# A change to a kernel

A Trainium2 kernel in raw Bass. Each change is traced through the code before it is run; then its result is given, and at the end why.

## The inputs

From the reference program:

~~~python
D_MODEL = 1024
BATCH = 1
SEQ = 256
DEPTH = 2
N_MIXERS = 4
ALPHA = (2.0 * DEPTH) ** 0.25
BETA = (8.0 * DEPTH) ** -0.25
LN_EPS = 1e-5
NEG_INF = -1e30
TINY = 1e-30
ROPE_THETA = 10000.0
MLSTM_HEADS = 8
MLSTM_QK_DIM = D_MODEL // MLSTM_HEADS // 2
MLSTM_V_DIM = D_MODEL // MLSTM_HEADS
MLSTM_CONV = 4
MLSTM_CHUNK = 64
NSA_HEADS = 16
NSA_KV_HEADS = 4
NSA_HEAD_DIM = D_MODEL // NSA_HEADS
CMP_STRIDE = 16
CMP_BLK = 2 * CMP_STRIDE
SEL_BLK = 64
N_SEL = 16
NSA_WINDOW = 512
NSA_QB = 32
FORCE_SCORE = 1e4
DIL_HEADS = 16
DIL_HEAD_DIM = D_MODEL // DIL_HEADS
DIL_GROUPS = ((128, 1), (512, 4), (2048, 16))
POOL_WINDOWS = (2, 4, 8, 16)
POOL_GROUP = D_MODEL // len(POOL_WINDOWS)
N_EXPERTS = 64
TOP_K = 8
N_EXPERT_GROUPS = 8
TOPK_GROUPS = 4
EXPERT_FF = 256
SHARED_FF = 256
ROUTED_SCALE = 2.5
ROW_BLK = 128
PLE_DIM = 256
kernel_name = "hybrid_mlstm_nsa_dilated_pool_moe"
~~~

The reference program's inputs, by name, type and shape:

~~~text
x: float32 [1, 256, 1024]
p: float32 [2, 1, 256, 256]
ln_g: float32 [2, 2, 1024]
ln_b: float32 [2, 2, 1024]
mlstm_w_in: float32 [1, 1024, 3088]
mlstm_conv: float32 [1, 4, 1024]
mlstm_ig_bias: float32 [1, 8]
mlstm_fg_bias: float32 [1, 8]
mlstm_norm_g: float32 [1, 1024]
mlstm_w_out: float32 [1, 1024, 1024]
nsa_w_in: float32 [1, 1024, 2608]
nsa_cmp_pos_k: float32 [1, 32, 64]
nsa_cmp_pos_v: float32 [1, 32, 64]
nsa_cmp_wk: float32 [1, 32, 64, 64]
nsa_cmp_wv: float32 [1, 32, 64, 64]
nsa_w_out: float32 [1, 1024, 1024]
dil_w_in: float32 [0, 1024, 7168]
dil_w_out: float32 [0, 1024, 1024]
pool_w: float32 [0, 4, 256, 256]
pool_scale: float32 [0, 1024]
router_w: float32 [2, 1024, 64]
router_bias: float32 [2, 64]
exp_w_gate: float32 [2, 64, 1024, 256]
exp_w_up: float32 [2, 64, 1024, 256]
exp_w_down: float32 [2, 64, 256, 1024]
sh_w_gate: float32 [2, 1024, 256]
sh_w_up: float32 [2, 1024, 256]
sh_w_down: float32 [2, 256, 1024]
ple_w: float32 [2, 256, 1024]
ple_gate_w: float32 [2, 1024, 1024]
~~~

## The kernel

This version passes the check below. Parts that the changes do not touch are left out, as marked.

~~~python
from contextlib import ExitStack
import numpy as np
# ... lines 3 to 8 stand in the diff
P = 128
D = 1024
T = 256
NT = T // P
KD = D // P
DEPTH = 2
# ... lines 15 to 17 left out
MH, MDK, MDV, MCONV = 8, 64, 128, 4
NH, NG, NDH = 16, 4, 64
NJ = NH // NG
CSTR, CBLK = 16, 32
NCMP = T // CSTR - 1
NE, TOPK, NEG, TOPG, FF = 64, 8, 8, 4, 256
SCALE_R = 2.5
PLE = 256
# ... lines 26 to 34 stand in the diff
    heads = [("S", 0)]
    for h in range(MH):
        heads += ([("S", h + 1)] if h + 1 < MH else []) + [("num", h)]
# ... lines 38 to 40 left out
def nsa_groups():
    units = []
    for u in range(NUNIT + 1):
        units += ([("US", u)] if u < NUNIT else []) + ([("UT", u - 1)] if u else [])
    return ([("x1T", g) for g in range(4)] + ["g", "pos"]
            + ["q0", "q1", "rq0", "q2", "rq1", "q3", "rq2", "kc", "rq3", "vc", "ks", "vs", "rks", "kw", "vw", "rkw"]
# ... lines 47 to 53 stand in the diff
for _layer, _mixer in enumerate((mlstm_groups(), nsa_groups())):
    _before, _after = tail_groups(_layer)
    for _g in [(_layer, g) for g in _mixer] + _before:
# ... lines 57 to 60 left out
    for _g in _after:
# ... lines 62 to 64 left out
LOOP_PIECES = 3 * EPB
PIECE_LOOP, PIECE_MIX, PIECE_OUT, PIECE_SH, PIECE_PLE = [], [], [], [], []
_n = 0
for _layer in range(DEPTH):
# ... lines 69 to 75 left out
    _n += LOOP_PIECES * N_BODIES
    PIECE_PLE.append(_n)
    _n += 5
# ... lines 79 to 85 stand in the diff
for _layer in range(DEPTH):
    _names = ([("qk", g) for g in range(4)] + [("v", g) for g in range(4)] + [("o", g) for g in range(4)] if _layer == 0
              else ["q0", "q1", "q2", "q3", "kc", "vc", "ks", "vs", "kw", "vw"])
    for _j, _g in enumerate(_names):
        USED[PIECE_MIX[_layer] + _j] = ("bank", AT[(_layer, _g)])
    for _j in range(4):
        _rows += 1
        USED[PIECE_OUT[_layer] + _j] = ("rows", _rows)
    USED[PIECE_SH[_layer]] = ("bank", AT[(_layer, "sh_gate")])
    USED[PIECE_SH[_layer] + 1] = ("bank", AT[(_layer, "sh_up")])
    _rows += 1
    USED[PIECE_SH[_layer] + 2] = ("rows", _rows)
# ... lines 98 to 108 stand in the diff
    USED[PIECE_PLE[_layer] + 4] = ("bank", AT[(_layer, ("pg", 3))])
CONST_COLS = {}
def constants():
    parts = []
    def add(name, a):
        a = np.asarray(a, np.float32).reshape(P, -1)
        at = sum(x.shape[1] for x in parts)
        CONST_COLS[name] = (at, at + a.shape[1])
        parts.append(a)
    idx = np.arange(P)
# ... lines 119 to 133 left out
    half = NDH // 2
# ... lines 135 to 143 left out
    add("cos_c", cos)
    add("sin_c", sin)
    t = idx[:, None, None] + P * np.arange(NT)[None, :, None]
# ... lines 147 to 152 stand in the diff
class Chain:
    def __init__(self, eng, semaphore):
        self.eng, self.sem, self.n = eng, semaphore, {}
    def step(self, ins, semaphore=None):
        s = semaphore or self.sem
        self.n[str(s)] = n = self.n.get(str(s), 0) + 1
        ins.then_inc(s, 1)
        self.eng.wait_ge(s, n)
# ... lines 161 to 168 stand in the diff
                sems[name] = ctx.enter_context(nc.semaphore(name))
            return sems[name]
        ring = sb("ring", [P, RING, SLOT])
        x = sb("x", [P, NT, D])
        xT = sb("xT", [P, KD, T])
        z = sb("z", [P, NT, D])
        bufA = sb("bufA", [P, 2048])
        bufB = sb("bufB", [P, NT * MH * (MDV + 1)])
        bufC = sb("bufC", [P, 2048])
        bufD = sb("bufD", [P, 2048])
# ... lines 179 to 182 left out
        silu = sb("silu", [P, 2, 512])
        hid = sb("hid", [P, 2, 512])
        cw_b = sb("cw_b", [P, EPB, T])
# ... lines 186 to 196 stand in the diff
        rank = sb("rank", [P, NT * NEG])
        gcmp = sb("gcmp", [P, NT, NEG, NEG])
        geq = sb("geq", [P, NT, NEG, NEG])
        rsum = sb("rsum", [P, NT])
        lnst = sb("lnst", [P, NT, 2, 6])
        lnmv = sb("lnmv", [P, NT, 2])
# ... lines 203 to 209 stand in the diff
        hst = sb("hst", [P, 6])
        pos_in = sb("pos_in", [CBLK, 2, P])
# ... lines 212 to 216 left out
        cst16 = sb("cst16", [P, NT, NH])
        nden = sb("nden", [P, NT, NH])
# ... lines 219 to 225 stand in the diff
        ident = cst("ident")
        landed = [sem(f"landed{s}") for s in range(RING)]
# ... lines 228 to 234 stand in the diff
            eng.wait_ge(bank_full[AT[g] % NB_WORK], AT[g] // NB_WORK + 1)
            return work[AT[g] % NB_WORK]
        def free(ins, g):
            return ins.then_inc(bank_free[AT[g] % NB_WORK], 1)
        def wait_free(pe, g):
            if AT[g] >= NB_WORK:
                pe.wait_ge(bank_free[AT[g] % NB_WORK], AT[g] // NB_WORK)
            return work[AT[g] % NB_WORK]
        def wait_read(eng, g):
            eng.wait_ge(bank_free[AT[g] % NB_WORK], AT[g] // NB_WORK + 1)
        qk = bufA[:].rearrange("p (c t) -> p c t", c=8)
        v_aug = bufB[:].rearrange("p (t h e) -> p t h e", t=NT, h=MH)
# ... lines 247 to 252 stand in the diff
        hid_flat = hid[:].rearrange("p b c -> p (b c)")
        def decay(h):
# ... lines 255 to 274 left out
        u_p = [silu_flat[:, 0:384], silu_flat[:, 384:768]]
        u_pT = [bufD[:, 0:384], bufD[:, 384:768]]
# ... lines 277 to 282 stand in the diff
            def col(w, lo):
                return w.rearrange("(p k) n -> p k n", k=KD)[:, :, lo:lo + 256]
            def row(w, j, k=KD):
                return w.rearrange("(p k) n -> p k n", k=k)[:, 2 * j:2 * j + 2, :]
            def wait_slot(n, i=0):
# ... lines 288 to 294 stand in the diff
                wait_slot(n)
                dst = ring[:, n % RING, :].rearrange("p (k n) -> p k n", k=src.shape[1])
                sp.dma_start(dst, src).then_inc(landed[n % RING], 16)
            for layer in range(DEPTH):
                w_in = a["mlstm_w_in" if layer == 0 else "nsa_w_in"][0]
                w_out = a["mlstm_w_out" if layer == 0 else "nsa_w_out"][0]
                n0 = PIECE_MIX[layer]
                for j in range(PIECES_MIX[layer]):
                    if layer == 1 and j < 4:
                        wait_slot(n0 + j)
                        dst = ring[:, (n0 + j) % RING, :].rearrange("p (k c g n) -> p k c g n", k=KD, c=2, g=2)
                        for c in range(2):
                            for par in range(2):
                                lo = ((2 * (j // 2) + par) * NJ + (j % 2) * 2 + c) * NDH
                                src = w_in.rearrange("(p k) n -> p k n", k=KD)[:, :, lo:lo + NDH]
                                sp.dma_start(dst[:, :, c, par, :], src).then_inc(landed[(n0 + j) % RING], 16)
# ... lines 311 to 317 left out
                n0 = PIECE_LOOP[layer]
                exp_w = {k: a[n][layer] for k, n in (("g", "exp_w_gate"), ("u", "exp_w_up"), ("d", "exp_w_down"))}
                for j, (kind, e) in enumerate(BODY):
                    wait_slot(n0 + j)
                    src = exp_w[kind][e].rearrange("(p k) n -> p (k n)", p=P)
                    sp.dma_start(ring[:, (n0 + j) % RING, :], src).then_inc(landed[(n0 + j) % RING], 16)
                with sp.Fori(0, N_BODIES - 1) as i:
                    for j, (kind, e) in enumerate(BODY):
# ... lines 326 to 335 stand in the diff
        @block.gpsimd
        def _(pool):
# ... lines 338 to 345 left out
            pool.dma_start(ln_p[:, 0, :], a["mlstm_norm_g"][0].partition_broadcast(P)).then_inc(sem("ld_norm"), 16)
            for layer in range(DEPTH):
                if layer:
                    pool.wait_ge(sem("cw_ready"), layer)
                pool.dma_start(router[:], a["router_w"][layer].rearrange("(p k) n -> p k n", k=KD)).then_inc(sem("ld_router"), 16)
                pool.dma_start(rbias[:], a["router_bias"][layer].partition_broadcast(P)).then_inc(sem("ld_router"), 16)
                if layer == 1:
# ... lines 353 to 358 left out
                    for i, n in enumerate(("nsa_cmp_wk", "nsa_cmp_wv")):
                        for par in range(2):
                            dst = cmp_w[i][par * NDH:(par + 1) * NDH]
                            pool.dma_start(dst, a[n][0].rearrange("l d e -> d l e")).then_inc(sem("ld_cmpw"), 16)
                for k in range(2):
                    if layer or k:
                        pool.wait_ge(sem("ln_done"), 2 * layer + k)
                    else:
                        pool.wait_ge(sem("norm_g_used"), 1)
                    pool.dma_start(ln_p[:, 0, :], a["ln_g"][layer, k].partition_broadcast(P)).then_inc(sem("ld_ln"), 16)
                    pool.dma_start(ln_p[:, 1, :], a["ln_b"][layer, k].partition_broadcast(P)).then_inc(sem("ld_ln"), 16)
                    if k == 0:
# ... lines 371 to 386 stand in the diff
            def transposes(layer, name, src):
                for g in range(4):
# ... lines 389 to 394 left out
            def piece(n):
                pe.wait_ge(landed[n % RING], landed_value(n))
# ... lines 397 to 412 left out
            def rows_to_acc(srcT, n, j, first, last_piece):
# ... lines 414 to 419 left out
                return last.then_inc(rows_used, 1)
# ... lines 421 to 600 left out
            def tail(layer):
                pe.wait_ge(sem("ln_done"), 2 * layer + 1)
                transposes(layer, "xT", x[:])
                for g in range(4):
                    wait_read(pe, (layer, ("xT", g)))
                pe.wait_ge(sem("ld_router"), 32 * (layer + 1))
                ps = wait_free(pe, (layer, "logits"))
# ... lines 608 to 614 left out
                wait_read(pe, (layer, "sh_up"))
                pe.wait_ge(sem("acc_read"), 2 * layer + 1)
# ... lines 617 to 651 stand in the diff
                ps = wait_free(pe, (layer, "pT"))
                for k in range(2):
# ... lines 654 to 663 left out
                banks = [wait_free(pe, (layer, ("pg", q))) for q in range(4)]
                for j in range(4):
                    w = piece(n + 1 + j).rearrange("p (k c) -> p k c", k=2)
                    for i in range(2):
                        for q in range(4):
                            t, half = q // 2, q % 2
# ... lines 670 to 673 left out
                    if j < 3:
                        last.then_inc(rows_used, 1)
# ... lines 676 to 680 left out
        def _(act):
            af = nc.scalar.activation
            chain = Chain(act, sem("act_step"))
            def mlstm():
                act.wait_ge(sem("gabs"), 1)
                chain.step(af(gbuf[:, 2, :], gbuf[:, 2, :], ACT.Exp, scale=-1.0))
                af(gbuf[:, 2, :], gbuf[:, 2, :], ACT.Ln, bias=1.0).then_inc(sem("glog"), 1)
                act.wait_ge(sem("gneg"), 1)
                af(gbuf[:, 6, :], gbuf[:, 6, :], ACT.Exp).then_inc(sem("grows"), 1)
# ... lines 690 to 696 left out
                for g in range(4):
                    ps = wait_full(act, (0, ("v", g)))
                    src = ps[:, :].rearrange("p (t h e) -> p t h e", t=NT, h=2)
# ... lines 700 to 702 left out
                for g in range(4):
                    ps = wait_full(act, (0, ("o", g)))
                    src = ps[:, :].rearrange("p (t c) -> p t c", t=NT)
# ... lines 706 to 708 left out
            def norm(n):
                act.wait_ge(sem("ln_var"), n)
                af(lnmv[:, :, 1], lnmv[:, :, 1], ACT.Sqrt).then_inc(sem("ln_std"), 1)
            def nsa():
# ... lines 713 to 724 left out
                af(cs_s[:, :, :, 0:NCMP], cs_s[:, :, :, 0:NCMP], ACT.Exp, scale=NDH ** -0.5).then_inc(sem("cs_exp"), 1)
# ... lines 726 to 733 left out
                for u in range(NUNIT):
# ... lines 735 to 745 left out
                       accum_out=nden[:, 1, h:h + 1]).then_inc(sem("u_exp"), 1)
                    if u:
# ... lines 748 to 765 stand in the diff
                    free(af(sig_o[:, q // 2, (q % 2) * 512:(q % 2 + 1) * 512], ps[:, :], ACT.Sigmoid), (layer, ("pg", q)))
            mlstm()
# ... lines 768 to 773 left out
        def _(dve):
            chain = Chain(dve, sem("dve_step"))
            step = chain.step
            copy, ts, tt, stt = nc.vector.tensor_copy, nc.vector.tensor_scalar, nc.vector.tensor_tensor, nc.vector.scalar_tensor_tensor
            def copies_T(layer, name, dst):
                for g in range(4):
                    ps = wait_full(dve, (layer, (name, g)))
# ... lines 781 to 786 stand in the diff
                ts(gbuf[:, 0, :], ps[0:MH, 0:T], gbias[:, 0:1], None, ALU.add)
                free(ts(gbuf[:, 1, :], ps[0:MH, T:2 * T], gbias[:, 1:2], None, ALU.add), (0, "gates"))
                wait_read(dve, (0, "gates"))
                stt(gbuf[:, 2, :], gbuf[:, 1, :], -1.0, gbuf[:, 1, :], ALU.mult, ALU.max).then_inc(sem("gabs"), 1)
# ... lines 791 to 796 left out
                ts(gbuf[:, 5, :], gbuf[:, 5, :], -1.0, None, ALU.mult).then_inc(sem("gneg"), 1)
# ... lines 798 to 800 left out
                for g in range(4):
                    ps = wait_full(dve, (0, ("qk", g)))
                    for c in range(2):
                        ch = 2 * g + c
                        y, src = qk[:, ch, :], ps[:, c * T:(c + 1) * T]
# ... lines 806 to 844 left out
                ts(hmv[:, :, :, 1], hmv[:, :, :, 1], EPS, None, ALU.add).then_inc(sem("hvar"), 1)
# ... lines 846 to 854 left out
                step(last, sem("norm_g_used"))
                for g in range(4):
# ... lines 857 to 865 stand in the diff
                for t in range(NT):
                    for half in range(2):
# ... lines 868 to 872 left out
                ts(lnmv[:, :, 1], lnmv[:, :, 1], EPS, None, ALU.add).then_inc(sem("ln_var"), 1)
# ... lines 874 to 882 left out
                step(last, sem("ln_done"))
            def choose(layer):
                wait_read(dve, (layer, "logits"))
# ... lines 886 to 895 left out
                for t in range(NT):
                    other = g3[:, t, :].unsqueeze(1).to_broadcast([P, NEG, NEG])
                    own = g3[:, t, :].unsqueeze(2).to_broadcast([P, NEG, NEG])
# ... lines 899 to 913 left out
                step(last)
                for t in range(NT):
# ... lines 916 to 927 stand in the diff
                free(copy(posT[:].rearrange("p i l -> p (i l)"), ps[:, 0:2 * CBLK]), (1, "pos"))
                wait_read(dve, (1, "pos"))
# ... lines 930 to 940 left out
                def with_positions(i, name):
                    ps = wait_full(dve, (1, name))
                    for half in range(2):
                        for g in range(2):
                            src = ps[:, g * T:(g + 1) * T].rearrange("p (c l) -> p c l", l=CSTR)
# ... lines 946 to 959 left out
                for par in range(2):
                    rows = slice(par * NDH, (par + 1) * NDH)
# ... lines 962 to 1009 left out
                def gather_half(br, half):
# ... lines 1011 to 1013 left out
                    else:
                        dve.wait_ge(sem("u_pv"), NH * (br - 1) + 8 * (half + 1))
# ... lines 1016 to 1036 left out
                for u in range(NUNIT):
# ... lines 1038 to 1045 left out
                    ts(nmax[:, u % 2, :], nmax[:, u % 2, :], NDH ** -0.5, None, ALU.mult).then_inc(sem("u_max"), 1)
# ... lines 1047 to 1050 left out
            def tail(layer):
                copies_T(layer, "xT", xT)
                choose(layer)
# ... lines 1054 to 1083 stand in the diff
                    step(tt(z[:, t, c], sig_o[:, t, c], acc[:, t, c], ALU.mult))
                    last = tt(x[:, t, c], x[:, t, c], z[:, t, c], ALU.add)
# ... lines 1086 to 1111 left out
~~~

## The check

Each version is built for the chip and then run in the instruction-level simulator with its race detector on. The run must end, and the outputs must be finite and agree with the reference within bounds. A version can fail by a data race, a semaphore race, a deadlock, NaN or inf, wrong values, a read of memory that it has not written, or a refusal by the build. The simulator fills memory that was never written with NaN and refuses most reads of bytes that still belong to an earlier tile.

## Change 1, to the kernel above

~~~diff
--- before.py
+++ after.py
@@ -3,6 +3,8 @@
 import concourse.bass as bass
 from concourse import mybir
 F32 = mybir.dt.float32
+BF16 = mybir.dt.bfloat16
+I32 = mybir.dt.int32
 ALU = mybir.AluOpType
 ACT = mybir.ActivationFunctionType
 AX = mybir.AxisListType
@@ -26,9 +28,13 @@
 SLOT = 2048
 RING = 12
 EPB = 4
+CAP = 64
+NBLK = T // CAP
+NE_PAD = NE + 2
+MORE = 32
 NB_WORK = 4
 def tail_groups(layer):
-    before = [("xT", g) for g in range(4)] + ["logits", "sh_gate", "sh_up", "cwT"]
+    before = [("xT", g) for g in range(4)] + ["logits", "sh_gate", "sh_up", "rank", "xgL", "xgH"]
     after = [("xT2", g) for g in range(4)] + ["pT"] + [("pg", q) for q in range(4)]
     return [(layer, g) for g in before], [(layer, g) for g in after]
 def mlstm_groups():
@@ -47,7 +53,9 @@
             + ["cmp0", "cmp1", "kcrot", "vcT"] + [("cs", t, par) for t in range(NT) for par in range(2)]
             + [("pcT", 0), ("pcT", 1)] + units + [("nT", g) for g in range(4)])
 NUNIT = 2 * NH
-LOOP_GROUPS = 2 * EPB
+BODY_GROUPS = [("gu", 0), ("gu", 1), ("xgL", 1), ("xgH", 1), ("y", 0, 0), ("y", 0, 1),
+               ("gu", 2), ("gu", 3), ("y", 1, 0), ("y", 1, 1), ("xgL", 0), ("xgH", 0)]
+LOOP_GROUPS = len(BODY_GROUPS)
 N_BODIES = NE // EPB
 AT, LOOP_AT = {}, []
 _n = 0
@@ -79,7 +87,8 @@
 def landed_value(n):
     extra = sum(3 for m in range(PIECE_MIX[1], PIECE_MIX[1] + 4) if m <= n and m % RING == n % RING)
     return 16 * (n // RING + 1 + extra)
-BODY = [("g", 0), ("u", 0), ("g", 1), ("u", 1), ("d", 0), ("g", 2), ("u", 2), ("d", 1), ("g", 3), ("u", 3), ("d", 2), ("d", 3)]
+MORE_PIECE = [n + 5 for n in PIECE_PLE]
+BODY = [("g", 0), ("u", 0), ("g", 1), ("u", 1), ("d", 0), ("d", 1), ("g", 2), ("u", 2), ("g", 3), ("u", 3), ("d", 2), ("d", 3)]
 USED = {}
 _rows = 0
 ROWS_BEFORE_LOOP = []
@@ -98,11 +107,13 @@
     ROWS_BEFORE_LOOP.append(_rows)
     for _i in range(N_BODIES):
         for _j, (_kind, _e) in enumerate(BODY):
-            if _kind == "d":
+            if _kind == "d" and _e % 2 == 0:
                 _rows += 1
-                USED[PIECE_LOOP[_layer] + _i * LOOP_PIECES + _j] = ("rows", _rows)
+                _how = ("rows", _rows)
             else:
-                USED[PIECE_LOOP[_layer] + _i * LOOP_PIECES + _j] = ("bank", LOOP_AT[_layer] + _i * LOOP_GROUPS + 2 * _e + (_kind == "u"))
+                _g = ("y", _e // 2, 1) if _kind == "d" else ("gu", _e)
+                _how = ("bank", LOOP_AT[_layer] + _i * LOOP_GROUPS + BODY_GROUPS.index(_g))
+            USED[PIECE_LOOP[_layer] + _i * LOOP_PIECES + _j] = _how
     for _j in range(4):
         _rows += 1
         USED[PIECE_PLE[_layer] + _j] = ("rows", _rows)
@@ -147,6 +158,12 @@
     ok = end[None, None, :] <= t
     add("cmask_add", np.where(ok, 0.0, -BIG))
     add("cmask_mul", np.where(ok, 1.0, 0.0))
+    add("iota", np.broadcast_to(np.arange(CAP)[None, :], (P, CAP)))
+    add("earlier", idx[:, None] < idx[None, :])
+    add("ones", np.ones((P, P)))
+    b = np.arange(1, NBLK)[None, :]
+    add("blk_floor", np.broadcast_to(CAP * b, (P, NE, NBLK - 1)))
+    add("blk_id", np.broadcast_to(NBLK * np.arange(NE)[:, None] + b, (P, NE, NBLK - 1)))
     add("before", np.broadcast_to(np.arange(NEG)[None, :] < np.arange(NEG)[:, None], (P, NEG, NEG)))
     return np.concatenate(parts, 1)
 CONSTS = constants()
@@ -161,8 +178,8 @@
 def build(nc, a, out):
     ctx = ExitStack()
     with ctx:
-        def sb(name, shape):
-            return ctx.enter_context(nc.sbuf_tensor(name, shape, F32))
+        def sb(name, shape, dt=F32):
+            return ctx.enter_context(nc.sbuf_tensor(name, shape, dt))
         sems = {}
         def sem(name):
             if name not in sems:
@@ -186,11 +203,20 @@
         p_in = sb("p_in", [P, NT, PLE])
         pT = sb("pT", [P, 2, T])
         wgates = sb("wgates", [P, KD, 48])
-        cwT = sb("cwT", [NE, T])
+        onehot = sb("onehot", [P, NT, 2, CAP], BF16)
+        weighted_1h = sb("weighted_1h", [P, NT, 2, CAP])
+        scatter = sb("scatter", [P, T])
+        slot_of = sb("slot_of", [P, NT, NE_PAD])
+        more_cand = sb("more_cand", [P, NE, NBLK - 1])
+        more_f = sb("more_f", [P, MORE])
+        more_i = sb("more_i", [P, MORE], I32)
+        more_blk = sb("more_blk", [P, MORE], I32)
+        more_base = sb("more_base", [P, MORE])
+        shifted = sb("shifted", [P, NT])
         score = sb("score", [P, NT, NE])
         biased = sb("biased", [P, NT, NE])
         cand = sb("cand", [P, NT, NE])
-        cw = sb("cw", [P, NT, NE])
+        cw = sb("cw", [P, NT, NE_PAD])
         top8 = sb("top8", [P, NT, 8])
         grp8 = sb("grp8", [P, NT * NEG, 8])
         grp = sb("grp", [P, NT * NEG])
@@ -203,7 +229,6 @@
         conv_in = sb("conv_in", [32, P])
         conv_w = sb("conv_w", [P, 32])
         gbias = sb("gbias", [MH, 2])
-        gbuf = sb("gbuf", [MH, 8, T])
         gtok = sb("gtok", [P, 4, MH])
         den2 = sb("den2", [P, 2])
         hmv = sb("hmv", [P, NT, MH, 2])
@@ -219,7 +244,6 @@
         nmax = sb("nmax", [P, 2, NT])
         acc = ctx.enter_context(nc.psum_tensor("acc", [P, NT, D], F32))
         work = [ctx.enter_context(nc.psum_tensor(f"work{b}", [P, 512], F32)) for b in range(NB_WORK)]
-        cw_dram = nc.dram_tensor("cw_dram", [DEPTH, NE, T], F32, kind="Internal").ap()
         def cst(name):
             lo, hi = CONST_COLS[name]
             return const[:, lo:hi]
@@ -228,7 +252,24 @@
         rows_used = sem("rows_used")
         bank_full = [sem(f"bank_full{b}") for b in range(NB_WORK)]
         bank_free = [sem(f"bank_free{b}") for b in range(NB_WORK)]
-        ld_cwb = [sem(f"ld_cwb{e}") for e in range(EPB)]
+        loop_uses = LOOP_GROUPS // NB_WORK
+        more_landed = [[sem(f"more_landed{layer}{k}") for k in "gud"] for layer in range(DEPTH)]
+        more_done = [sem(f"more_done{layer}") for layer in range(DEPTH)]
+        more = [{n: sem(f"more_{n}{layer}") for n in ("hot", "xg", "xg_read", "gu", "silu", "hid", "y", "y_read", "own")} for layer in range(DEPTH)]
+        def loop_bank(layer, g):
+            n = LOOP_AT[layer] + BODY_GROUPS.index(g)
+            return n % NB_WORK, n // NB_WORK
+        def loop_full(eng, layer, g, i):
+            b, use = loop_bank(layer, g)
+            eng.wait_ge(bank_full[b], i * loop_uses + (use + 1))
+            return work[b]
+        def loop_wait_free(pe, layer, g, i):
+            b, use = loop_bank(layer, g)
+            pe.wait_ge(bank_free[b], i * loop_uses + use)
+            return work[b]
+        def loop_read(eng, layer, g, i, last_body=False):
+            b, use = loop_bank(layer, g)
+            eng.wait_ge(bank_free[b], i * loop_uses + (use + 1 - (loop_uses if last_body else 0)))
         def full(ins, g):
             return ins.then_inc(bank_full[AT[g] % NB_WORK], 1)
         def wait_full(eng, g):
@@ -247,6 +288,7 @@
         sig_o = bufC[:].rearrange("p (t c) -> p t c", t=NT)
         hm = bufD[:].rearrange("p (t h e) -> p t h e", t=NT, h=MH)
         hm_flat = bufD[:].rearrange("p (t c) -> p t c", t=NT)
+        gbuf = bufD[0:MH, :].rearrange("p (r t) -> p r t", r=8)
         mixT = bufA[:].rearrange("p (k t) -> p k t", k=KD)
         z_flat = z[:].rearrange("p t c -> p (t c)")
         silu_flat = silu[:].rearrange("p b c -> p (b c)")
@@ -277,6 +319,13 @@
         def head_rows(h):
             g = h // NJ
             return slice((g % 2) * NDH, (g % 2 + 1) * NDH), g // 2, (g // 2) * NJ + h % NJ
+        x_part = [bufA[:].bitcast(BF16).rearrange("p (s t d) -> p s t d", s=2, t=NT)[:, s] for s in range(2)]
+        x_part.append(bufC[:].bitcast(BF16).rearrange("p (s t d) -> p s t d", s=2, t=NT)[:, 0])
+        x_rest = bufD[:].rearrange("p (t d) -> p t d", t=NT)
+        xg = z[:, 1, :].rearrange("p (k c) -> p k c", k=KD)
+        y_sb = z[:, 0, :]
+        sil_e = [silu[:, 0, 128 * b:128 * (b + 1)] for b in range(2)]
+        hid_e = [hid[:, 0, 128 * b:128 * (b + 1)] for b in range(2)]
         block = ctx.enter_context(nc.Block())
         @block.sync
         def _(sp):
@@ -288,7 +337,7 @@
                 if n >= RING:
                     how, at = USED[n - RING]
                     if how == "rows":
-                        sp.wait_ge(rows_used, i * EPB + at)
+                        sp.wait_ge(rows_used, i * (EPB // 2) + at)
                     else:
                         sp.wait_ge(bank_full[at % NB_WORK], i * (LOOP_GROUPS // NB_WORK) + (at // NB_WORK + 1))
             def load(n, src):
@@ -326,10 +375,22 @@
                         wait_slot(n0 + LOOP_PIECES + j, i)
                         src = exp_w[kind][bass.ds(i * EPB + (EPB + e), 1)].rearrange("a (p k) n -> p (a k n)", p=P)
                         sp.dma_start(ring[:, (n0 + j) % RING, :], src).then_inc(landed[(n0 + j) % RING], 16)
+                n0 = MORE_PIECE[layer]
+                for j in range(3):
+                    wait_slot(n0 + j)
+                sp.wait_ge(more_done[layer], 1)
+                with sp.Fori(0, MORE) as m:
+                    block_id = sp.value_load(more_i[0:1, bass.ds(m, 1)], min_val=0, max_val=NE * NBLK - 1)
+                    with sp.If(block_id > 0):
+                        sp.wait_ge(more_done[layer], m + 1)
+                        for j, kind in enumerate("gud"):
+                            src = exp_w[kind][bass.ds(block_id // NBLK, 1)].rearrange("a (p k) n -> p (a k n)", p=P)
+                            sp.dma_start(ring[:, (n0 + j) % RING, :], src).then_inc(more_landed[layer][j], 16)
                 n0 = PIECE_PLE[layer]
                 load(n0, row(a["ple_w"][layer], 0, 2))
                 for j in range(4):
                     load(n0 + 1 + j, row(a["ple_gate_w"][layer], j))
+                sp.wait_ge(sem("experts_done"), layer + 1)
             sp.wait_ge(sem("ple_done"), DEPTH)
             sp.dma_start(out[0].rearrange("(t p) d -> p t d", p=P), x[:]).then_inc(sem("stored"), 16)
             sp.wait_ge(sem("stored"), 16)
@@ -371,16 +432,11 @@
                         if layer:
                             wait_read(pool, (0, "pT"))
                         pool.dma_start(p_in[:], a["p"][layer, 0].rearrange("(t p) d -> p t d", p=P)).then_inc(sem("ld_p"), 16)
-                        wait_read(pool, (layer, "cwT"))
-                        pool.dma_start(cw_dram[layer], cwT[:]).then_inc(sem("cw_stored"), 16)
-                        pool.wait_ge(sem("cw_stored"), 16 * (layer + 1))
-                        for e in range(EPB):
-                            pool.dma_start(cw_b[:, e, :], cw_dram[layer, e].partition_broadcast(P)).then_inc(ld_cwb[e], 16)
-                        with pool.Fori(0, N_BODIES - 1) as i:
-                            for e in range(EPB):
-                                pool.wait_ge(sem("hid_ready"), i * EPB + (layer * (NE + 1) + 1 + e + 1))
-                                src = cw_dram[layer][bass.ds(i * EPB + (EPB + e), 1)].rearrange("a t -> (a t)").partition_broadcast(P)
-                                pool.dma_start(cw_b[:, e, :], src).then_inc(ld_cwb[e], 16)
+                        pool.wait_ge(sem("x_part"), 3 * layer + 1)
+                        tt = nc.gpsimd.tensor_tensor
+                        tt(x_rest, x[:], x_part[0], ALU.subtract).then_inc(sem("x_rest"), 1)
+                        pool.wait_ge(sem("x_part"), 3 * layer + 2)
+                        tt(x_rest, x_rest, x_part[1], ALU.subtract).then_inc(sem("x_rest"), 1)
         @block.tensor
         def _(pe):
             mm = nc.tensor.matmul
@@ -617,35 +673,133 @@
                 hid_v = hid[:].rearrange("p b (f t) -> p b f t", f=2)
                 rows_to_acc(hid_v[:, 1], n + 2, 0, True, True)
                 pe.wait_ge(sem("cw_ready"), layer + 1)
-                ps = wait_free(pe, (layer, "cwT"))
-                for t in range(NT):
-                    last = nc.tensor.transpose(ps[0:NE, t * P:(t + 1) * P], cw[:, t, :], ident)
-                full(last, (layer, "cwT"))
-                g0, n0 = LOOP_AT[layer], PIECE_LOOP[layer]
-                uses = LOOP_GROUPS // NB_WORK
+                ps = wait_free(pe, (layer, "rank"))
+                mm(ps[:, 0:NE], cst("earlier"), cand[:, 0, :], start=True, stop=True)
+                mm(ps[:, NE:2 * NE], cst("ones"), cand[:, 0, :], start=True, stop=False)
+                mm(ps[:, NE:2 * NE], cst("earlier"), cand[:, 1, :], start=False, stop=True)
+                mm(ps[:, 2 * NE:3 * NE], cst("ones"), cand[:, 0, :], start=True, stop=False)
+                last = mm(ps[:, 2 * NE:3 * NE], cst("ones"), cand[:, 1, :], start=False, stop=True)
+                full(last, (layer, "rank"))
+                def gather(banks, n_slots):
+                    per = KD // len(banks)
+                    last = []
+                    for k in range(KD):
+                        dst = banks[k // per][:, (k % per) * n_slots:(k % per + 1) * n_slots]
+                        for s in range(3):
+                            for t in range(NT):
+                                hot = onehot[:, t].rearrange("p b c -> p (b c)")[:, 0:n_slots]
+                                ins = mm(dst, x_part[s][:, t, k::KD], hot, start=(s == 0 and t == 0), stop=(s == 2 and t == NT - 1))
+                        if k % per == per - 1:
+                            last.append(ins)
+                    return last
+                def gate_up(ps, w_gate, w_up, slots):
+                    for i, w in enumerate((w_gate, w_up)):
+                        w = w.rearrange("p (k c) -> p k c", k=KD)
+                        for c in range(2):
+                            for k in range(KD):
+                                dst = ps[:, (2 * i + c) * CAP:(2 * i + c + 1) * CAP]
+                                last = mm(dst, w[:, k, c::2], xg[:, k, slots], start=(k == 0), stop=(k == KD - 1))
+                    return last
+                def down(banks, rows, h, w):
+                    w = w.rearrange("p (k c) -> p k c", k=2)
+                    last = []
+                    for half in range(2):
+                        for k in range(2):
+                            ins = mm(banks[half][rows, :], h[:, k * CAP:(k + 1) * CAP], w[:, k, half * 512:(half + 1) * 512],
+                                     start=(k == 0), stop=(k == 1))
+                        last.append(ins)
+                    return last
+                def turn_onehot(ps, n_slots):
+                    for t in range(NT):
+                        src = weighted_1h[:, t].rearrange("p b c -> p (b c)")[:, 0:n_slots]
+                        last = nc.tensor.transpose(ps[0:n_slots, 256 + t * P:256 + (t + 1) * P], src, ident)
+                    return last
+                def scatter_add(n_slots):
+                    for t in range(NT):
+                        for half in range(2):
+                            last = mm(acc[:, t, half * 512:(half + 1) * 512], scatter[0:n_slots, t * P:(t + 1) * P],
+                                      y_sb[0:n_slots, half * 512:(half + 1) * 512], start=False, stop=True, skip_group_check=True)
+                    return last
+                pe.wait_ge(sem("x_part"), 3 * (layer + 1))
+                pe.wait_ge(sem("hot_ready"), layer * (NE // 2 + 1) + 1)
+                banks = [wait_free(pe, (layer, n)) for n in ("xgL", "xgH")]
+                for n, last in zip(("xgL", "xgH"), gather(banks, 2 * CAP)):
+                    full(last, (layer, n))
+                n0 = PIECE_LOOP[layer]
                 with pe.Fori(0, N_BODIES) as i:
-                    for j, (kind, e) in enumerate(BODY):
-                        n = n0 + j
-                        w = ring[:, n % RING, :]
+                    def loop_piece(kind, e):
+                        n = n0 + BODY.index((kind, e))
                         pe.wait_ge(landed[n % RING], i * 16 + landed_value(n))
-                        if kind == "d":
-                            wv = w.rearrange("p (k c) -> p k c", k=2)
-                            pe.wait_ge(sem("hid_ready"), i * EPB + (layer * (NE + 1) + 1 + e + 1))
-                            for k in range(2):
-                                for t in range(NT):
+                        return ring[:, n % RING, :]
+                    def loop_fills(ins, g):
+                        ins.then_inc(bank_full[loop_bank(layer, g)[0]], 1)
+                    for pair in range(2):
+                        for b in range(2):
+                            e = 2 * pair + b
+                            w = [loop_piece(k, e) for k in "gu"]
+                            ps = loop_wait_free(pe, layer, ("gu", e), i)
+                            if b == 0:
+                                if pair:
+                                    loop_read(pe, layer, ("xgL", 1), i)
+                                    loop_read(pe, layer, ("xgH", 1), i)
+                                else:
+                                    loop_read(pe, layer, ("xgL", 0), i, last_body=True)
+                                    loop_read(pe, layer, ("xgH", 0), i, last_body=True)
+                            last = gate_up(ps, w[0], w[1], slice(b * CAP, (b + 1) * CAP))
+                            if b == 0:
+                                loop_fills(last, ("gu", e))
+                                if pair:
                                     for half in range(2):
-                                        last = mm(acc[:, t, half * 512:(half + 1) * 512], hid_v[:, e % 2, k, t * P:(t + 1) * P],
-                                                  wv[:, k, half * 512:(half + 1) * 512], start=False, stop=True, skip_group_check=True)
-                            last.then_inc(rows_used, 1)
-                        else:
-                            g = g0 + 2 * e + (kind == "u")
-                            wv = w.rearrange("p (k c) -> p k c", k=KD)
-                            pe.wait_ge(bank_free[g % NB_WORK], i * uses + g // NB_WORK)
-                            ps = work[g % NB_WORK]
-                            for c in range(2):
-                                for k in range(KD):
-                                    last = mm(ps[:, c * T:(c + 1) * T], wv[:, k, c::2], xT[:, k, :], start=(k == 0), stop=(k == KD - 1))
-                            last.then_inc(bank_full[g % NB_WORK], 1)
+                                        loop_read(pe, layer, ("y", 0, half), i)
+                                    scatter_add(2 * CAP)
+                            else:
+                                pe.wait_ge(sem("weighted_ready"), i * 2 + (layer * (NE // 2 + 1) + pair + 1))
+                                loop_fills(turn_onehot(ps, 2 * CAP), ("gu", e))
+                        if pair == 0:
+                            pe.wait_ge(sem("hot_ready"), i * 2 + (layer * (NE // 2 + 1) + 2))
+                            banks = [loop_wait_free(pe, layer, (n, 1), i) for n in ("xgL", "xgH")]
+                            for n, last in zip(("xgL", "xgH"), gather(banks, 2 * CAP)):
+                                loop_fills(last, (n, 1))
+                        banks = [loop_wait_free(pe, layer, ("y", pair, half), i) for half in range(2)]
+                        for b in range(2):
+                            e = 2 * pair + b
+                            pe.wait_ge(sem("hid_ready"), i * EPB + (layer * NE + e + 1))
+                            w = loop_piece("d", e)
+                            last = down(banks, slice(b * CAP, (b + 1) * CAP), hid_e[b], w)
+                            if b == 0:
+                                last[1].then_inc(rows_used, 1)
+                            else:
+                                for half in range(2):
+                                    loop_fills(last[half], ("y", pair, half))
+                    pe.wait_ge(sem("hot_ready"), i * 2 + (layer * (NE // 2 + 1) + 3))
+                    banks = [loop_wait_free(pe, layer, (n, 0), i) for n in ("xgL", "xgH")]
+                    for n, last in zip(("xgL", "xgH"), gather(banks, 2 * CAP)):
+                        loop_fills(last, (n, 0))
+                    for half in range(2):
+                        loop_read(pe, layer, ("y", 1, half), i)
+                    loop_read(pe, layer, ("gu", 3), i)
+                    scatter_add(2 * CAP)
+                for g in BODY_GROUPS[-NB_WORK:]:
+                    loop_read(pe, layer, g, N_BODIES - 1)
+                pe.wait_ge(more_done[layer], 1)
+                s = more[layer]
+                with pe.Fori(0, MORE) as m:
+                    block_id = pe.value_load(more_i[0:1, bass.ds(m, 1)], min_val=0, max_val=NE * NBLK - 1)
+                    with pe.If(block_id > 0):
+                        pe.wait_ge(s["hot"], m + 1)
+                        gather([work[0]], CAP)[0].then_inc(s["xg"], 1)
+                        w = []
+                        for j in range(3):
+                            pe.wait_ge(more_landed[layer][j], m * 16 + 16)
+                            w.append(ring[:, (MORE_PIECE[layer] + j) % RING, :])
+                        pe.wait_ge(s["xg_read"], m + 1)
+                        gate_up(work[1], w[0], w[1], slice(0, CAP))
+                        turn_onehot(work[1], CAP).then_inc(s["gu"], 1)
+                        pe.wait_ge(s["hid"], m + 1)
+                        down(work[2:4], slice(0, CAP), hid_e[0], w[2])[1].then_inc(s["y"], 1)
+                        pe.wait_ge(s["y_read"], m + 1)
+                        scatter_add(CAP).then_inc(more_done[layer], 1)
+                pe.drain().then_inc(sem("experts_done"), 1)
                 pe.wait_ge(sem("ln_done"), 2 * layer + 2)
                 transposes(layer, "xT2", x[:])
                 pe.wait_ge(sem("ld_p"), 16 * (layer + 1))
@@ -748,18 +902,39 @@
                         turned(u - 1)
                 turned(NUNIT - 1)
             def tail(layer):
+                act.wait_ge(sem("ln_done"), 2 * layer + 1)
+                nc.scalar.copy(x_part[0], x[:]).then_inc(sem("x_part"), 1)
                 ps = wait_full(act, (layer, "logits"))
                 free(af(score[:].rearrange("p t e -> p (t e)"), ps[:, 0:NT * NE], ACT.Sigmoid), (layer, "logits"))
+                for s in range(1, 3):
+                    act.wait_ge(sem("x_rest"), 2 * layer + s)
+                    nc.scalar.copy(x_part[s], x_rest).then_inc(sem("x_part"), 1)
                 ps = wait_full(act, (layer, "sh_gate"))
                 free(af(silu[:, 1, :], ps[:, :], ACT.Silu), (layer, "sh_gate"))
-                wait_read(act, (layer, "sh_up"))
-                g0, uses = LOOP_AT[layer], LOOP_GROUPS // NB_WORK
+                ps = wait_full(act, (layer, "xgL"))
+                free(nc.scalar.copy(xg[:, 0:4, :].rearrange("p k c -> p (k c)"), ps[:, :]), (layer, "xgL"))
                 with act.Fori(0, N_BODIES) as i:
-                    for e in range(EPB):
-                        g = g0 + 2 * e
-                        act.wait_ge(bank_full[g % NB_WORK], i * uses + (g // NB_WORK + 1))
-                        act.wait_ge(sem("hid_ready"), i * EPB + (layer * (NE + 1) + e))
-                        af(silu[:, e % 2, :], work[g % NB_WORK][:, :], ACT.Silu).then_inc(bank_free[g % NB_WORK], 1)
+                    def read(ins, g):
+                        ins.then_inc(bank_free[loop_bank(layer, g)[0]], 1)
+                    for pair in range(2):
+                        for b in range(2):
+                            ps = loop_full(act, layer, ("gu", 2 * pair + b), i)
+                            af(sil_e[b], ps[:, 0:2 * CAP], ACT.Silu).then_inc(sem("silu_ready"), 1)
+                        for g, dst in (((("xgL", 1), xg), (("y", 0, 0), None)) if pair == 0 else ((("y", 1, 0), None), (("xgL", 0), xg))):
+                            ps = loop_full(act, layer, g, i)
+                            if dst is None:
+                                read(nc.scalar.copy(y_sb[:, 0:512], ps[:, :]), g)
+                            else:
+                                read(nc.scalar.copy(xg[:, 0:4, :].rearrange("p k c -> p (k c)"), ps[:, :]), g)
+                act.wait_ge(more_done[layer], 1)
+                s = more[layer]
+                with act.Fori(0, MORE) as m:
+                    block_id = act.value_load(more_i[0:1, bass.ds(m, 1)], min_val=0, max_val=NE * NBLK - 1)
+                    with act.If(block_id > 0):
+                        act.wait_ge(s["xg"], m + 1)
+                        nc.scalar.copy(xg[:, :, 0:CAP], work[0][:, :].rearrange("p (k c) -> p k c", k=KD)).then_inc(s["xg_read"], 1)
+                        act.wait_ge(s["gu"], m + 1)
+                        af(sil_e[0], work[1][:, 0:2 * CAP], ACT.Silu).then_inc(s["silu"], 1)
                 norm(2 * layer + 2)
                 for q in range(4):
                     ps = wait_full(act, (layer, ("pg", q)))
@@ -781,6 +956,8 @@
                     free(copy(dst[:, 2 * g:2 * g + 2, :].rearrange("p k t -> p (k t)"), ps[:, :]), (layer, (name, g)))
             def mlstm():
                 copies_T(0, "x0T", xT)
+                nc.vector.memset(slot_of[:], -1.0)
+                step(nc.vector.memset(cw[:], 0.0))
                 step(nc.vector.memset(gbuf[:, 7, :], 1.0))
                 ps = wait_full(dve, (0, "gates"))
                 dve.wait_ge(sem("ld_gbias"), 32)
@@ -857,9 +1034,13 @@
                     wait_read(dve, (0, ("o", g)))
                 tt(bufD[:], bufD[:], bufC[:], ALU.mult).then_inc(sem("mix_ready"), 1)
                 copies_T(0, "mT", mixT)
+            iota_pair = cst("iota").unsqueeze(1).unsqueeze(1).to_broadcast([P, NT, 2, CAP])
             def norm(n):
                 layer, k = (n - 1) // 2, (n - 1) % 2
-                dve.wait_ge(rows_used, ROWS_BEFORE_LOOP[layer] + (NE if k else -1))
+                if k == 0:
+                    dve.wait_ge(rows_used, ROWS_BEFORE_LOOP[layer] - 1)
+                else:
+                    dve.wait_ge(sem("experts_done"), layer + 1)
                 for t in range(NT):
                     last = stt(z[:, t, :], x[:, t, :], ALPHA, acc[:, t, :], ALU.mult, ALU.add)
                 step(last, sem("acc_read"))
@@ -916,12 +1097,34 @@
                     last = nc.vector.match_replace(cand[:, t, :], top8[:, t, :], biased[:, t, :], -3e38)
                 step(last)
                 step(tt(cand[:], cand[:], biased[:], ALU.not_equal))
-                step(tt(cw[:], cand[:], score[:], ALU.mult))
-                step(nc.vector.reduce_sum(rsum[:], cw[:], axis=AX.X))
+                step(tt(cw[:, :, 0:NE], cand[:], score[:], ALU.mult))
+                step(nc.vector.reduce_sum(rsum[:], cw[:, :, 0:NE], axis=AX.X))
                 step(nc.vector.reciprocal(rsum[:], rsum[:]))
                 for t in range(NT):
-                    last = ts(cw[:, t, :], cw[:, t, :], rsum[:, t:t + 1], SCALE_R, ALU.mult, ALU.mult)
+                    last = ts(cw[:, t, 0:NE], cw[:, t, 0:NE], rsum[:, t:t + 1], SCALE_R, ALU.mult, ALU.mult)
                 last.then_inc(sem("cw_ready"), 1)
+            def assign_slots(layer):
+                ps = wait_full(dve, (layer, "rank"))
+                step(stt(slot_of[:, :, 0:NE], ps[:, 0:2 * NE].rearrange("p (t e) -> p t e", t=NT), 1.0, cand[:], ALU.add, ALU.mult))
+                step(ts(slot_of[:, :, 0:NE], slot_of[:, :, 0:NE], -1.0, None, ALU.add))
+                more_v = more_cand[:].rearrange("p e b -> p (e b)")
+                count = ps[:, 2 * NE:3 * NE].unsqueeze(2).to_broadcast([P, NE, NBLK - 1])
+                free(tt(more_cand[:], count, cst("blk_floor").rearrange("p (e b) -> p e b", e=NE), ALU.is_gt), (layer, "rank"))
+                wait_read(dve, (layer, "rank"))
+                make_hot(0)
+                step(tt(more_v, more_v, cst("blk_id"), ALU.mult))
+                for r in range(MORE // 8):
+                    step(nc.vector.max(more_f[:, 8 * r:8 * r + 8], more_v))
+                    step(nc.vector.match_replace(more_v, more_f[:, 8 * r:8 * r + 8], more_v, 0.0))
+                step(copy(more_i[:], more_f[:]))
+                step(ts(more_blk[:], more_i[:], NBLK - 1, None, ALU.bitwise_and))
+                step(ts(more_base[:], more_blk[:], float(CAP), None, ALU.mult), more_done[layer])
+            def make_hot(first):
+                slot = slot_of[:, :, bass.ds(first, 2)].unsqueeze(3).to_broadcast([P, NT, 2, CAP])
+                tt(onehot[:], iota_pair, slot, ALU.is_equal).then_inc(sem("hot_ready"), 1)
+            def make_weighted(first):
+                weight = cw[:, :, bass.ds(first, 2)].unsqueeze(3).to_broadcast([P, NT, 2, CAP])
+                tt(weighted_1h[:], onehot[:], weight, ALU.mult).then_inc(sem("weighted_ready"), 1)
             def nsa():
                 copies_T(1, "x1T", xT)
                 ps = wait_full(dve, (1, "pos"))
@@ -1054,30 +1257,72 @@
                 ps = wait_full(dve, (layer, "sh_up"))
                 wait_read(dve, (layer, "sh_gate"))
                 free(tt(hid[:, 1, :], silu[:, 1, :], ps[:, :], ALU.mult), (layer, "sh_up"))
-                ps = wait_full(dve, (layer, "cwT"))
-                free(copy(cwT[:], ps[0:NE, 0:T]), (layer, "cwT"))
-                nc.vector.memset(rsum[:], 0.0).then_inc(sem("hid_ready"), 1)
-                g0, uses = LOOP_AT[layer], LOOP_GROUPS // NB_WORK
+                assign_slots(layer)
+                hot0 = layer * (NE // 2 + 1)
+                dve.wait_ge(sem("hot_ready"), hot0 + 1)
+                make_weighted(0)
+                ps = wait_full(dve, (layer, "xgH"))
+                free(copy(xg[:, 4:8, :].rearrange("p k c -> p (k c)"), ps[:, :]), (layer, "xgH"))
                 with dve.Fori(0, N_BODIES) as i:
-                    for e in range(EPB):
-                        g = g0 + 2 * e + 1
-                        dve.wait_ge(bank_full[g % NB_WORK], i * uses + (g // NB_WORK + 1))
-                        dve.wait_ge(bank_free[(g - 1) % NB_WORK], i * uses + ((g - 1) // NB_WORK + 1))
-                        s = silu[:, e % 2, :]
-                        tt(s, s, work[g % NB_WORK][:, :], ALU.mult).then_inc(bank_free[g % NB_WORK], 1)
-                        dve.wait_ge(rows_used, i * EPB + (ROWS_BEFORE_LOOP[layer] + e - 1))
-                        dve.wait_ge(ld_cwb[e], i * 16 + (16 * layer * N_BODIES + 16))
-                        dve.wait_ge(bank_free[g % NB_WORK], i * uses + (g // NB_WORK + 1))
-                        s3 = s.rearrange("p (f t) -> p f t", f=2)
-                        h3 = hid[:, e % 2, :].rearrange("p (f t) -> p f t", f=2)
-                        w3 = cw_b[:, e, :].unsqueeze(1).to_broadcast([P, 2, T])
-                        last = tt(h3, s3, w3, ALU.mult)
-                        last.then_inc(sem("hid_ready"), 1)
+                    def read(ins, g):
+                        ins.then_inc(bank_free[loop_bank(layer, g)[0]], 1)
+                    def hidden(pair, b):
+                        e = 2 * pair + b
+                        ps = loop_full(dve, layer, ("gu", e), i)
+                        dve.wait_ge(sem("silu_ready"), i * EPB + (layer * NE + e + 1))
+                        tt(hid_e[b], sil_e[b], ps[:, 2 * CAP:4 * CAP], ALU.mult).then_inc(sem("hid_ready"), 1)
+                        return ps
+                    for pair in range(2):
+                        if pair == 0:
+                            dve.wait_ge(sem("weighted_ready"), i * 2 + (hot0 + 1))
+                            make_hot(i * EPB + 2)
+                        ps = hidden(pair, 0)
+                        dve.wait_ge(sem("hid_ready"), i * EPB + (layer * NE + 2 * pair + 1))
+                        read(nc.vector.memset(rsum[:], 0.0), ("gu", 2 * pair))
+                        ps = hidden(pair, 1)
+                        read(copy(scatter[:], ps[:, 256:512]), ("gu", 2 * pair + 1))
+                        dve.wait_ge(sem("hot_ready"), i * 2 + (hot0 + pair + 2))
+                        if pair == 0:
+                            make_weighted(i * EPB + 2)
+                            ps = loop_full(dve, layer, ("xgH", 1), i)
+                            read(copy(xg[:, 4:8, :].rearrange("p k c -> p (k c)"), ps[:, :]), ("xgH", 1))
+                            dve.wait_ge(sem("weighted_ready"), i * 2 + (hot0 + 2))
+                            make_hot(i * EPB + EPB)
+                            ps = loop_full(dve, layer, ("y", 0, 1), i)
+                            read(copy(y_sb[:, 512:1024], ps[:, :]), ("y", 0, 1))
+                        else:
+                            make_weighted(i * EPB + EPB)
+                            ps = loop_full(dve, layer, ("y", 1, 1), i)
+                            read(copy(y_sb[:, 512:1024], ps[:, :]), ("y", 1, 1))
+                            ps = loop_full(dve, layer, ("xgH", 0), i)
+                            read(copy(xg[:, 4:8, :].rearrange("p k c -> p (k c)"), ps[:, :]), ("xgH", 0))
+                s = more[layer]
+                dve.wait_ge(sem("weighted_ready"), hot0 + NE // 2 + 1)
+                with dve.Fori(0, MORE) as m:
+                    block_id = dve.value_load(more_i[0:1, bass.ds(m, 1)], min_val=0, max_val=NE * NBLK - 1)
+                    with dve.If(block_id > 0):
+                        dve.wait_ge(more_done[layer], m + 1)
+                        e = block_id // NBLK
+                        ts(shifted[:], slot_of[:, :, bass.ds(e, 1)].rearrange("p t e -> p (t e)"), more_base[:, bass.ds(m, 1)], None,
+                           ALU.subtract).then_inc(s["own"], 1)
+                        dve.wait_ge(s["own"], m * 2 + 1)
+                        iota = cst("iota").unsqueeze(1).to_broadcast([P, NT, CAP])
+                        tt(onehot[:, :, 0, :], iota, shifted[:].unsqueeze(2).to_broadcast([P, NT, CAP]), ALU.is_equal).then_inc(s["own"], 1)
+                        dve.wait_ge(s["own"], m * 2 + 2)
+                        weight = cw[:, :, bass.ds(e, 1)].to_broadcast([P, NT, CAP])
+                        tt(weighted_1h[:, :, 0, :], onehot[:, :, 0, :], weight, ALU.mult).then_inc(s["hot"], 1)
+                        dve.wait_ge(s["gu"], m + 1)
+                        dve.wait_ge(s["silu"], m + 1)
+                        tt(hid_e[0], sil_e[0], work[1][:, 2 * CAP:4 * CAP], ALU.mult)
+                        copy(scatter[0:CAP, :], work[1][0:CAP, 256:512]).then_inc(s["hid"], 1)
+                        dve.wait_ge(s["y"], m + 1)
+                        copy(y_sb[0:CAP, 0:512], work[2][0:CAP, :])
+                        copy(y_sb[0:CAP, 512:1024], work[3][0:CAP, :]).then_inc(s["y_read"], 1)
                 norm(2 * layer + 2)
                 copies_T(layer, "xT2", xT)
                 ps = wait_full(dve, (layer, "pT"))
                 free(copy(pT[:].rearrange("p k t -> p (k t)"), ps[:, :]), (layer, "pT"))
-                dve.wait_ge(rows_used, ROWS_BEFORE_LOOP[layer] + NE + 1)
+                dve.wait_ge(rows_used, ROWS_BEFORE_LOOP[layer] + NE // 2 + 1)
                 for q in range(4):
                     t, c = q // 2, slice((q % 2) * 512, (q % 2 + 1) * 512)
                     wait_read(dve, (layer, ("pg", q)))
~~~

### Trace

1. The hunks, in order.
- dtypes BF16 and I32; CAP=64, NBLK=4, NE_PAD=66, MORE=32; "cwT" in the groups becomes "rank","xgL","xgH".
- BODY_GROUPS has 12 entries, so LOOP_GROUPS=12. BODY is reordered, and only even "d" pieces count in rows_used.
- MORE_PIECE=PIECE_PLE+5; new constants; `sb` takes a dtype.
- cwT, cw_dram, ld_cwb and the `gbuf` tile go; onehot, weighted_1h, scatter, slot_of, more_* and shifted come; cw is padded to 66; gbuf becomes a view of bufD.
- SP gets an overflow loop and a wait on experts_done. Pool computes x_rest in place of the cw broadcast.
- PE, ACT and DVE get gather, expert, scatter and overflow loops. `norm` waits on experts_done for k=1.

2. Space. Added per partition: onehot 512, weighted_1h 1024, scatter 1024, slot_of 528, more_cand 768, four 128-byte tiles, shifted 8, cw 16, and constants (64+128+128+192+192)·4=2816, in all 7208 bytes. Removed: cwT 1024 and gbuf 8·256·4=8192. The total shrinks.

3. Banks of the loop. PE fills gu0, gu1, xgL1, xgH1, y00, y01, gu2, gu3, y10, y11, xgL0, xgH0, exactly BODY_GROUPS. Each is freed once: even gu by the rsum memset, odd gu by the scatter copy, xgL and y·0 by ACT, xgH and y·1 by DVE. With 12 groups each bank gets three uses a body, so `i * loop_uses + use` holds for i=0, 7 and 15. At i=0 `last_body=True` subtracts 3 uses, which names group LOOP_AT-2, the pre-loop "xgL", and -1, "xgH". Those are the right groups.

4. Can the loop lock? y00 (index 4) needs gu0 freed, which needs hid from DVE, which precedes y. gu2 (6) needs xgL1 read by ACT, queued before y00. The first odd gu needs weighted_ready 1, given by make_weighted(0); pair 1 needs 2, given before DVE's xgH1 copy. hot_ready goes 1, then 2 and 3 per body, ending at 33=NE//2+1; weighted_ready also ends at 33. ACT's order silu, silu, xgL1, y00, then silu, silu, y10, xgL0 matches PE's. No cycle appears.

5. Is `scatter` landed before scatter_add for pair 0, where PE has no loop_read of gu1? It waits on y01 (index 5), the same bank as gu1 (index 1), so the count includes gu1's free. For pair 1, gu3 (7) and y11 (9) are different banks, and `loop_read(pe, layer, ("gu", 3), i)` stands there.

6. WAR on shared tiles. sil_e[b] is rewritten after gu2 is full, and PE passed hid_ready for e=0,1 before filling it. hid_e is rewritten after gu2 fills, behind down(0) on PE; the Trainium skill's TensorE page says matmuls start and complete in program order. onehot is rewritten after xgH full and `weighted_ready` i*2+hot0+1. weighted_1h is rewritten after the odd gu is full, behind the transposes. y_sb is rewritten after y full, behind the earlier scatter_add. xg is rewritten after xg full, behind gate_up.

7. PSUM collisions. ACT and DVE both read a gu bank; DVE waits silu_ready i*4+layer*64+e+1 first. The transposes precede the full increment on the odd bank. In the overflow loop DVE waits s["silu"] before work[1]. The two y row halves are written to separate quadrants, and full comes only with b=1.

8. Accumulation bits. The gather, gate_up and rank groups in a bank run one after another, never open together, so a later start clears only finished groups. acc keeps its bits from the shared expert's first pass; scatter_add uses start=False. That adds.

9. Rows and ring. rows_used rises twice a body (d0, d2), matching `i * (EPB // 2) + at`; the DVE wait NE//2+1 replaces NE+1. d odd waits for ("y",pair,1), filled after both downs. The overflow slots are those of pieces PIECE_PLE-7..-5, that is d1, g2, u2 of the last body, waited by wait_slot. The next layer's pieces in those slots are held by `sp.wait_ge(sem("experts_done"), layer + 1)`. PLE pieces are issued before that wait, so PE is not starved.

10. Overflow numbers. Extra blocks number at most 2048/64=32=MORE. Ids 4e+b with b≥1 are nonzero and unique, so max sorts them first and zeros follow. more_done is 1 from DVE and m+2 after trip m, so `m + 1` suits SP and DVE. more_base is (id & 3)·64, formed in I32. At m=0 scatter is rewritten after s["gu"], behind the last scatter_add; onehot is rewritten after the last xgH copy. s["own"] is 2 per trip. At m=1 DVE waits more_done 2. more_i is overwritten in layer 1 only after all engines left the layer-0 loop, since the PLE stage depends on each.

11. Slot arithmetic. earlier[p',p]=p'<p as stationary gives the exclusive rank; tile 1 adds ones over tile 0. (rank+1)·cand-1 gives -1 for unchosen tokens, which iota never equals. The pads 64 and 65 hold -1 and 0 from the memsets, so make_hot(64) at i=15 reads written bytes inside 66. Features k::8 match "(p k) n"; c::2 matches the down layout.

12. x parts. ACT copies x to bf16 after ln_done, Pool subtracts after x_part 3·layer+1, ACT copies after x_rest, and Pool's second subtraction waits x_part +2. Three bf16 parts hold about 24 bits and onehot is exact. bufA, bufC and bufD are free then, since ln_done follows the mixer's output rows. sig_o in bufC is written after pg fills, behind every gather. z is dead after ln_done, and norm 2 waits for experts_done, put on a drain, which the PSUM page calls a true barrier.

13. Operands. GpSimd touches SBUF only. onehot's patterns have three free dims, and the instruction takes 3-D patterns by the DVE scalar-operand page. All DVE pairs start on partition 0. `for n, last in zip(...)` overwrites PE's `n` in tail; the old loop's `n = n0 + j` did too, so the PLE piece index must be set in the lines left out.

14. gbuf on bufD shares partitions 0..7 with hm. If a head's hm write came while gate rows were still read, values would break. decay(h) and the gate row consumers are left out; the printed lines show gate work up to "grows" ahead of the heads. This cannot be decided from print.

15. Weighing. No printed line yields a race, a lock or a bad value. The riskiest new access that print can settle is scatter_add's read of scatter and y_sb in each pair, closed by loop_read on y and gu3. The remaining doubt is the gbuf alias, then `slot_of[...]` rearranged "p t e -> p (t e)" with a size-1 e. The forecast is a pass.

Verdict before the run: it passes the check (chance of passing: 69 in 100).

### Result

The version passed the check.

## Why change 1 passed

A near version deadlocked:

~~~text
DeadlockException: Deadlock detected!
simulate(): machine quiescent with 24 timeline(s) still parked — deadlock:
  Core 0: PE waits for SP, SP waits for PE.
  The program has branches, so an instruction said to be still to come may never run.
  Core 0: PE is stuck at I-1184 (Matmult, kernel.py:708): landed11 (Sem111) is 48 and must be >= 64. SP I-136 (DMACopy, kernel.py:377) adds 16 on each pass of its loop, and SP is stuck in that loop at I-136; 4 more instructions would add to it.
  Core 0: SP is stuck at I-136 (DMACopy, kernel.py:377): rows_used (Sem112) is 9 and must be >= 10. PE I-1187 (Matmult, kernel.py:708) adds 1 on each pass of its loop, and PE is stuck in 
~~~

From that version to this one:

~~~diff
--- before.py
+++ after.py
@@ -338,5 +338,5 @@
                     how, at = USED[n - RING]
                     if how == "rows":
-                        sp.wait_ge(rows_used, i * EPB + at)
+                        sp.wait_ge(rows_used, i * (EPB // 2) + at)
                     else:
                         sp.wait_ge(bank_full[at % NB_WORK], i * (LOOP_GROUPS // NB_WORK) + (at // NB_WORK + 1))
~~~

The near version broke at the scale of the loop's ring wait. In the change only even "d" pieces count (`if _kind == "d" and _e % 2 == 0:`), and PE raises `rows_used` only under `if b == 0:`, so the count rises 2 per body, not EPB=4. `sp.wait_ge(rows_used, i * (EPB // 2) + at)` follows that.

Layer 0 has 4 output rows and 1 shared row before the loop, so at is 6 for d0 and 7 for d2. At i=1 SP refills d0's slot for body 2 and needs body 1's d0, which makes 8: 2+6=8.

The near version asks 4+6=10, which its message prints. After bodies 0 and 1 the count is 5+4=9, also printed. Only body 2's own d0 could make it 10, and that matmul waits for the very piece SP is holding back.

`landed11` fits: d0 is the fifth loop piece, and with 12+4+3=19 pieces before the loop its slot is 23 % 12 = 11, needing 32+2·16=64. The piece numbering is partly left out, so the slot is likely. The rule, that a wait must scale by the increments per trip, comes from the code and the message.

On a chip. No chip run of this version is shown, and a pass in the simulator leaves that open.

The trace in hindsight. Step 9 decided it: "rows_used rises twice a body (d0, d2), matching `i * (EPB // 2) + at`" is exactly the line the near version got wrong. The bank counts of step 3, the 7208 added bytes of step 2 and the totals of 33 in step 4 recount correctly.

Step 10 says "more_base is (id & 3)·64, formed in I32"; `more_base` is an F32 tile, and the I32 tiles are `more_i`, the ids, and `more_blk`, the masked ids.

Steps 13 and 14 left two doubts to unprinted lines: the resetting of PE's `n` and the gate rows of `gbuf` sharing bufD. The pass settles both for the simulator, and step 15's doubt about the size-1 rearrange too.

To carry over. When a change makes fewer instructions in a loop body raise a semaphore, recount its increments per trip and check the multiplier of the loop index in every wait on it, on the second trip as well as the first.
